# A change to a kernel

A Trainium2 kernel in Tile. Each change is traced through the code before it is run; then its result is given, and at the end why.

## The inputs

From the reference program:

~~~python
D_MODEL = 1024
BATCH = 1
SEQ = 2048
DEPTH = 1
EXPAND = 2
D_MIX = EXPAND * D_MODEL
D_CONV = D_MIX // 2
D_LRU = D_MIX - D_CONV
N_CONV_HEADS = 8
N_LRU_HEADS = 16
LRU_HEAD_DIM = D_LRU // N_LRU_HEADS
SHORT_CONV_WIDTH = 3
LRU_CONV_WIDTH = 4
RG_LRU_C = 8.0
RMS_EPS = 1e-6
IN_COLS = 4 * D_CONV + 2 * D_LRU
kernel_name = "hymba_shortconv_rglru_hybrid"
_drawn_inputs = setup_inputs
def setup_inputs(seed: int = 0) -> dict:
    key = jax.random.key(seed)
    ks = jax.random.split(key, 16)
    f32 = jnp.float32
    x = jax.random.normal(ks[0], (BATCH, SEQ, D_MODEL), f32)
    ln_g = 1.0 + 0.02 * jax.random.normal(ks[1], (D_MODEL,), f32)
    w_in = jax.random.normal(ks[2], (D_MODEL, IN_COLS), f32) * D_MODEL ** -0.5
    conv_w = jax.random.normal(ks[3], (SHORT_CONV_WIDTH, D_CONV), f32) * SHORT_CONV_WIDTH ** -0.5
    lru_conv_w = jax.random.normal(ks[4], (LRU_CONV_WIDTH, D_LRU), f32) * LRU_CONV_WIDTH ** -0.5
    lru_conv_b = 0.02 * jax.random.normal(ks[5], (D_LRU,), f32)
    w_a = jax.random.normal(ks[6], (N_LRU_HEADS, LRU_HEAD_DIM, LRU_HEAD_DIM), f32) * LRU_HEAD_DIM ** -0.5
    b_a = 0.02 * jax.random.normal(ks[7], (D_LRU,), f32)
    w_i = jax.random.normal(ks[8], (N_LRU_HEADS, LRU_HEAD_DIM, LRU_HEAD_DIM), f32) * LRU_HEAD_DIM ** -0.5
    b_i = 0.02 * jax.random.normal(ks[9], (D_LRU,), f32)
    a_init = jax.random.uniform(ks[10], (D_LRU,), f32, minval=0.9, maxval=0.999)
    lam = jnp.log(a_init) - jnp.log1p(-a_init)
    conv_out_g = 1.0 + 0.02 * jax.random.normal(ks[11], (D_CONV,), f32)
    lru_out_g = 1.0 + 0.02 * jax.random.normal(ks[12], (D_LRU,), f32)
    w_out = jax.random.normal(ks[13], (D_MIX, D_MODEL), f32) * D_MIX ** -0.5
    final_g = 1.0 + 0.02 * jax.random.normal(ks[14], (D_MODEL,), f32)
    return {"x": x, "ln_g": ln_g, "w_in": w_in, "conv_w": conv_w,
            "lru_conv_w": lru_conv_w, "lru_conv_b": lru_conv_b,
            "w_a": w_a, "b_a": b_a, "w_i": w_i, "b_i": b_i, "lam": lam,
            "conv_out_g": conv_out_g, "lru_out_g": lru_out_g,
            "w_out": w_out, "final_g": final_g}
def setup_inputs(seed=0):
    import zlib
    import numpy as np
    out = dict(_drawn_inputs(seed))
    spreads = {}
    factors = {'ln_g': 2.87,
     'b_a': 8.0,
     'b_i': 8.0,
     'conv_out_g': 32.34,
     'lru_out_g': 32.691,
     'final_g': 8.26,
     'lru_conv_b': 3.058}
    for name, (base, spread) in spreads.items():
        noise = np.random.default_rng([zlib.crc32(name.encode()), seed]).standard_normal(out[name].shape)
        drawn = base * np.exp(spread * noise) if base else spread * noise
        out[name] = __import__('jax').numpy.asarray(drawn.astype(out[name].dtype))
    for name, factor in factors.items():
        out[name] = (out[name] * factor).astype(out[name].dtype)
    return out
~~~

## The kernel

This version passes the check below.

~~~python
from contextlib import ExitStack
import numpy as np
import concourse.bass as bass
import concourse.bacc as bacc
import concourse.tile as tile
from concourse import mybir
from concourse.bass_utils import run_bass_kernel_spmd
from concourse.masks import make_identity
from concourse._compat import with_exitstack
F32 = mybir.dt.float32
F32R = mybir.dt.float32r
AF = mybir.ActivationFunctionType
ALU = mybir.AluOpType
P = 128
D = 1024
S = 2048
C = 512
NC = S // C
NB = C // P
KT = D // P
EPS = 1e-6
PE = mybir.EngineType.PE
R = 64
LN_G, CW, LW, LB, BA, BI, CG, LG = 0, 8, 32, 64, 72, 80, 88, 96
NPAR = 104
GB, GC, GX, GG, GLX, GLG = 0, 8, 16, 24, 32, 40
@with_exitstack
def hymba_kernel(ctx: ExitStack, tc: tile.TileContext, x, xt, w_in, par, lamc, w_gate, w_out, final_g, out):
    nc = tc.nc
    const = ctx.enter_context(tc.tile_pool(name="const", bufs=1))
    tp_ = ctx.enter_context(tc.tile_pool(name="tset", bufs=1))
    sp = ctx.enter_context(tc.tile_pool(name="sset", bufs=7))
    rawp = ctx.enter_context(tc.tile_pool(name="rawp", bufs=10))
    work = ctx.enter_context(tc.tile_pool(name="work", bufs=1))
    small = ctx.enter_context(tc.tile_pool(name="small", bufs=1))
    psu = ctx.enter_context(tc.tile_pool(name="psu", bufs=5, space=bass.MemoryType.PSUM))
    pss = ctx.enter_context(tc.tile_pool(name="pss", bufs=2, space=bass.MemoryType.PSUM))
    psn = ctx.enter_context(tc.tile_pool(name="psn", bufs=1, space=bass.MemoryType.PSUM))
    dram = ctx.enter_context(tc.tile_pool(name="dram", bufs=1, space=bass.MemoryType.DRAM))
    yd = [dram.tile([NB, P, 2 * KT, P], F32, name=f"yd{c}") for c in range(NC)]
    rsd = [dram.tile([NB, 3 * KT, P], F32, name=f"rsd{c}") for c in range(NC)]
    rsx = [dram.tile([NB, P], F32, name=f"rsx{c}") for c in range(2)]
    xnd = [dram.tile([KT, P, C], F32, name=f"xnd{c}") for c in range(2)]
    od = [dram.tile([P, D], F32, name=f"od{b}") for b in range(S // P)]
    def wt(tag, name, n=2 * C, dt=F32, bufs=1):
        return work.tile([P, n], dt, tag=tag, bufs=bufs, name=name)
    IG, O2 = 2, 3
    def piece(name):
        return rawp.tile([P, C], F32, tag="raw", name=name)
    xtags = [("o2", O2), ("o2", O2), ("o2", O2), ("ig", IG), ("ig", IG), ("t", 1), ("u", 1), ("r", 1)]
    x0 = [wt(tag, "x0", bufs=n) for tag, n in xtags]
    for b in range(NB):
        nc.sync.dma_start(x0[b], x[b * P:(b + 1) * P, :])
    pt = const.tile([P, NPAR], F32, name="pt")
    nc.scalar.dma_start(pt, par)
    ident = const.tile([P, P], F32, name="ident")
    make_identity(nc, ident)
    eps = const.tile([P, 1], F32, name="eps")
    nc.vector.memset(eps, EPS)
    warm = const.tile([P, 1], F32, name="warm")
    nc.scalar.activation(out=warm, in_=eps, func=AF.Sqrt)
    sel = const.tile([P, 3 * R], F32R, name="sel")
    nc.gpsimd.memset(sel.bitcast(F32), 0.0)
    nc.gpsimd.memset(sel.bitcast(F32)[:, R:R + 1], 1.0)
    nc.gpsimd.memset(sel.bitcast(F32)[:64, 2 * R:2 * R + 1], 1.0)
    nc.gpsimd.memset(sel.bitcast(F32)[64:, 2 * R + KT:2 * R + KT + 1], 1.0)
    inv_hd = const.tile([R, 1], F32, name="inv_hd")
    nc.vector.memset(inv_hd, 1.0 / 64)
    for i in range(2):
        nc.vector.memset(inv_hd[32 * i:32 * i + KT, :], 1.0 / 128)
    hx = const.tile([P, KT, 4], F32, name="hx")
    hp = const.tile([P, KT, 2], F32, name="hp")
    hl = const.tile([P, KT], F32, name="hl")
    klam = const.tile([P, KT], F32, name="klam")
    nklam = const.tile([P, KT], F32, name="nklam")
    def make_klam():
        lam = small.tile([P, KT], F32, tag="lam", name="lam")
        nc.sync.dma_start(lam, lamc)
        w = [small.tile([P, KT], F32, tag=f"kl{j}", name="kl") for j in range(4)]
        neg, s, s2, acc = w
        nc.vector.tensor_scalar(out=neg, in0=lam, scalar1=-1.0, scalar2=None, op0=ALU.mult)
        nc.vector.tensor_tensor(out=s, in0=lam, in1=neg, op=ALU.min)
        nc.scalar.activation(out=s, in_=s, func=AF.Exp)
        nc.vector.tensor_scalar(out=acc, in0=s, scalar1=2.0, scalar2=None, op0=ALU.add)
        nc.vector.reciprocal(out=acc, in_=acc)
        nc.vector.tensor_tensor(out=s, in0=s, in1=acc, op=ALU.mult)
        nc.vector.tensor_tensor(out=s2, in0=s, in1=s, op=ALU.mult)
        nc.vector.tensor_scalar(out=acc, in0=s2, scalar1=1.0 / 15, scalar2=1.0 / 13,
                                op0=ALU.mult, op1=ALU.add)
        for k in (11, 9, 7, 5, 3):
            nc.vector.tensor_tensor(out=acc, in0=acc, in1=s2, op=ALU.mult)
            nc.vector.tensor_scalar(out=acc, in0=acc, scalar1=1.0 / k, scalar2=None, op0=ALU.add)
        nc.vector.tensor_tensor(out=acc, in0=acc, in1=s2, op=ALU.mult)
        nc.vector.tensor_tensor(out=acc, in0=acc, in1=s, op=ALU.mult)
        nc.vector.tensor_tensor(out=acc, in0=acc, in1=s, op=ALU.add)
        nc.vector.tensor_scalar(out=neg, in0=neg, scalar1=0.0, scalar2=None, op0=ALU.max)
        nc.vector.scalar_tensor_tensor(out=acc, in0=acc, scalar=2.0, in1=neg,
                                       op0=ALU.mult, op1=ALU.add)
        nc.vector.tensor_scalar(out=nklam, in0=acc, scalar1=8.0, scalar2=None, op0=ALU.mult)
        nc.vector.tensor_scalar(out=klam, in0=acc, scalar1=-8.0, scalar2=None, op0=ALU.mult)
    fifo = []
    due = []
    def later(slots, f):
        due.append([slots, f])
    def tick():
        for item in due:
            item[0] -= 1
        now = [item for item in due if item[0] <= 0]
        due[:] = [item for item in due if item[0] > 0]
        for item in now:
            item[1]()
    def pop(n):
        n = max(n, -(-len(fifo) // 8))
        for _ in range(min(n, len(fifo))):
            fifo.pop(0)()
    def tt(out, a, b, op, eng=None):
        (eng or nc.vector).tensor_tensor(out=out, in0=a, in1=b, op=op)
    def split(v, hi, lo, eng):
        nc.scalar.copy(hi, v)
        tt(lo, v, hi.bitcast(F32), ALU.subtract, eng)
    def tmp():
        return small.tile([P, C], F32, tag="st", bufs=2, name="st")
    def s_groups(r, dst):
        a11, a12, a21, a22 = r
        t = {}
        def sp2(i, v, eng=None):
            hi = sp.tile([P, C], F32R, tag="sh", name="sh")
            lo = sp.tile([P, C], F32R, tag="sl", name="sl")
            dst[i] = (hi, lo)
            split(v, hi, lo, eng)
        def g1():
            t[1], t[2] = tmp(), tmp()
            tt(t[1], a21, a22, ALU.add)
            tt(t[2], t[1], a11, ALU.subtract)
            sp2(1, t[2])
        def g3():
            tt(a21, a11, a21, ALU.subtract)
            sp2(3, a21)
        def g5():
            tt(t[2], a12, t[2], ALU.subtract)
            sp2(5, t[2])
        return [lambda: sp2(0, a11, nc.gpsimd), g1, lambda: sp2(2, t[1]), g3,
                lambda: sp2(4, a12, nc.gpsimd), g5, lambda: sp2(6, a22, nc.gpsimd)]
    def t_groups(j, r, dst):
        t = {}
        def sp2(i, v, eng=None):
            hi = tp_.tile([P, C], F32R, tag=f"th{i}{j}", name="th")
            lo = tp_.tile([P, C], F32R, tag=f"tl{i}{j}", name="tl")
            dst[i, j] = (hi, lo)
            split(v, hi, lo, eng)
        def g1():
            b11, b12, b21, b22 = r
            t[1], t[2] = tmp(), tmp()
            tt(t[1], b12, b11, ALU.subtract)
            tt(t[2], b22, t[1], ALU.subtract)
            sp2(1, t[2])
        def g3():
            b11, b12, b21, b22 = r
            tt(b12, b22, b12, ALU.subtract)
            sp2(3, b12)
        def g6():
            b11, b12, b21, b22 = r
            tt(t[2], b21, t[2], ALU.subtract)
            sp2(6, t[2])
        return [lambda: sp2(0, r[0], nc.gpsimd), g1, lambda: sp2(2, t[1]), g3,
                lambda: sp2(4, r[2], nc.gpsimd), lambda: sp2(5, r[3], nc.gpsimd), g6]
    steps = [(kind, h, k) for h in range(2) for k in range(KT) for kind in "lab"]
    steps += [("o", ph, m) for ph in range(2) for m in range(KT)]
    cols = {"l": (GLX, GLG), "a": (GC, GX), "b": (GB, GG)}
    def set_of(n):
        kind, h, _ = steps[n]
        return h + (2 if kind == "o" else 0)
    def load_s(n):
        kind, h, k = steps[n]
        r = [piece("raw") for _ in range(4)]
        if kind != "o":
            for i in range(2):
                for q in range(2):
                    nc.sync.dma_start(r[2 * i + q], w_in[cols[kind][i] + k, q])
            return r
        for i in range(2):
            c, b = divmod(2 * k + i, NB)
            assert c < 2 or normed
            for q in range(2):
                zz, zr = r[2 * i + q].rearrange("p (k t) -> p k t", k=NB), piece("zr")
                k0 = (1 - h) * KT + q * NB
                nc.sync.dma_start(zz, yd[c][b, :, k0:k0 + NB, :])
                zr = zr.rearrange("p (k t) -> p k t", k=NB)
                if h == 1:
                    nc.sync.dma_start(zr, rsd[c][b:b + 1, k0:k0 + NB, :].broadcast_to((P, NB, P)))
                else:
                    nc.sync.dma_start(zr[:64], rsd[c][b:b + 1, k0:k0 + NB, :].broadcast_to((64, NB, P)))
                    k0 += KT
                    nc.sync.dma_start(zr[64:], rsd[c][b:b + 1, k0:k0 + NB, :].broadcast_to((64, NB, P)))
                tt(zz, zz, zr, ALU.mult)
        return r
    def load_t(s, j):
        r = [piece("traw") for _ in range(4)]
        for i in range(2):
            kt = j + i * NB
            for q in range(2):
                if s == 1:
                    src = xnd[q][kt]
                else:
                    k = kt + (3 - s) * KT
                    src = w_out[k * P:(k + 1) * P, q * C:(q + 1) * C]
                nc.sync.dma_start(r[2 * i + q], src)
        return r
    def rstd(rs, ss):
        nc.scalar.activation(out=rs, in_=ss, func=AF.Sqrt, scale=1.0 / D, bias=eps)
        nc.vector.reciprocal(out=rs, in_=rs)
    def norm_rows(b):
        junk = wt(("stA", "stB")[b % 2], "junk")
        ss = small.tile([P, 1], F32, tag="ss", bufs=4, name="ss")
        rs = small.tile([P, 1], F32, tag="rs", bufs=4, name="rs")
        nc.scalar.activation(out=junk, in_=x0[b], func=AF.Square, accum_out=ss)
        rstd(rs, ss)
        nc.vector.tensor_scalar(out=x0[b], in0=x0[b], scalar1=rs, scalar2=0.0,
                                op0=ALU.mult, op1=ALU.add)
    tpn = [0]
    def turn(c, kt, dst, spare=False):
        pool, tag = (psn, "norm") if spare else ((pss, "s"), (psu, "u"))[tpn[0] % 2]
        tp = pool.tile([P, C], F32, tag=tag, name="tp")
        for b in range(NB):
            nc.tensor.transpose(tp[:, b * P:(b + 1) * P], x0[c * NB + b][:, kt * P:(kt + 1) * P], ident)
        g = pt[:, LN_G + kt:LN_G + kt + 1]
        if tpn[0] % 2:
            nc.scalar.activation(out=dst, in_=tp, func=AF.Copy, scale=g)
        else:
            nc.vector.tensor_scalar(out=dst, in0=tp, scalar1=g, scalar2=None, op0=ALU.mult)
        tpn[0] += 1
    def second_sums():
        for c in range(2):
            ss = small.tile([P, NB], F32, tag="ss4", bufs=2, name="ss4")
            rs = small.tile([P, NB], F32, tag="rs4", bufs=2, name="rs4")
            for b in range(NB):
                def one(b=b, c=c, ss=ss):
                    t = wt(("stA", "stB")[b % 2], "xrow")
                    r0 = ((2 + c) * NB + b) * P
                    nc.sync.dma_start(t, x[r0:r0 + P, :])
                    nc.scalar.activation(out=t, in_=t, func=AF.Square, accum_out=ss[:, b:b + 1])
                yield one
            def last(c=c, ss=ss, rs=rs):
                rstd(rs, ss)
                nc.sync.dma_start(rsx[c].rearrange("b p -> p b"), rs)
            yield last
    def second_cols():
        for c in range(2):
            rb = [None]
            for kt in range(KT):
                def one(c=c, kt=kt, rb=rb):
                    if kt == 0:
                        rb[0] = small.tile([P, C], F32, tag="rb", name="rb")
                        nc.sync.dma_start(rb[0].rearrange("p (b q) -> p b q", b=NB),
                                          rsx[c].rearrange("(o b) p -> o b p", o=1).broadcast_to((P, NB, P)))
                    t = piece("xcol")
                    nc.sync.dma_start(t, xt[kt * P:(kt + 1) * P, (2 + c) * C:(3 + c) * C])
                    nc.vector.scalar_tensor_tensor(out=t, in0=t, scalar=pt[:, LN_G + kt:LN_G + kt + 1],
                                                   in1=rb[0], op0=ALU.mult, op1=ALU.mult)
                    nc.sync.dma_start(xnd[c][kt], t)
                yield one
    norm_ps = [None, 0]
    normed = []
    def head_norms(h):
        rs = small.tile([P, C], F32, tag="q1", name="hn")[:R]
        nc.scalar.activation(out=rs, in_=norm_ps[0], func=AF.Sqrt, scale=inv_hd, bias=eps[:R])
        nc.vector.reciprocal(out=rs, in_=rs)
        for i in range(2):
            nc.sync.dma_start(rsd[2 * h + i].rearrange("b h t -> h b t"),
                              rs[32 * i:32 * i + 3 * KT, :].rearrange("h (b t) -> h b t", b=NB))
    def head_sums(h, qh, ql, col, row):
        if norm_ps[1] == 0:
            norm_ps[0] = psn.tile([P, C], F32, tag="norm", name="norm_ps")[:R]
        for i in range(2):
            s0 = col - (32 * i + row)
            for q in (qh, ql):
                nc.tensor.matmul(norm_ps[0], sel[:, s0:s0 + R], q[:, i * C:(i + 1) * C],
                                 start=norm_ps[1] == 0, stop=norm_ps[1] == 8 * KT - 1)
                norm_ps[1] += 1
        if norm_ps[1] == 8 * KT:
            norm_ps[1] = 0
            head_norms(h)
            normed.extend([h] * h)
    def finish(h, kt, y, sil, q, gain, col, row):
        def f1():
            nc.vector.scalar_tensor_tensor(out=sil, in0=y, scalar=gain, in1=sil,
                                           op0=ALU.mult, op1=ALU.mult)
            for i in range(2):
                nc.sync.dma_start(yd[2 * h + i][:, :, kt, :].rearrange("b p t -> p b t"),
                                  sil[:, i * C:(i + 1) * C].rearrange("p (b t) -> p b t", b=NB))
        def f2():
            nc.scalar.activation(out=q, in_=y, func=AF.Square)
        def f3():
            qh, ql = wt("stA", "qh", dt=F32R), wt("stB", "ql", dt=F32R)
            nc.scalar.copy(qh, q)
            tt(ql, q, qh.bitcast(F32), ALU.subtract)
            later(3, lambda: head_sums(h, qh, ql, col, row))
        fifo.extend([f1, f2, f3])
    def silu(g):
        sg = [None]
        def f1():
            sg[0] = wt("ig", "sg", bufs=IG)
            nc.scalar.activation(out=sg[0], in_=g, func=AF.Sigmoid)
        def f2():
            tt(g, g, sg[0], ALU.mult, nc.gpsimd)
        fifo.extend([f1, f2])
    def load_gate_w(k):
        bd = piece("bd")[:, 0:2 * P].rearrange("p (h m) -> p h m", h=2)
        bh = small.tile([P, 2, P], F32R, tag="bh", name="bh")
        bl = small.tile([P, 2, P], F32R, tag="bl", name="bl")
        nc.sync.dma_start(bd, w_gate[k])
        nc.gpsimd.tensor_scalar(out=bh, in0=bd, scalar1=1.0, scalar2=0.0, op0=ALU.mult, op1=ALU.add)
        nc.gpsimd.tensor_tensor(out=bl, in0=bd, in1=bh.bitcast(F32), op=ALU.subtract)
        return bh, bl
    LO, HI = slice(0, 64), slice(64, P)
    N2 = 2 * C
    def lru(h, k):
        o1 = wt("o1", "xl", n=N2 + 4)
        g = wt("o2", "gl", bufs=O2)
        if h == 0:
            nc.gpsimd.memset(o1[:, 0:4], 0.0)
        else:
            nc.scalar.copy(o1[:, 0:4], hx[:, k, :])
        v = {}
        lw = [pt[:, LW + 8 * j + k:LW + 8 * j + k + 1] for j in range(4)]
        def c0():
            v["u"] = wt("u", "u")
            nc.scalar.activation(out=v["u"], in_=o1[:, 1:1 + N2], func=AF.Identity, scale=lw[0],
                                 bias=pt[:, LB + k:LB + k + 1])
        def cj(j):
            nc.vector.scalar_tensor_tensor(out=v["u"], in0=o1[:, 1 + j:1 + j + N2], scalar=lw[j],
                                           in1=v["u"], op0=ALU.mult, op1=ALU.add)
        def keep():
            if h == 0:
                nc.scalar.copy(hx[:, k, :], o1[:, N2:N2 + 4])
        def stack():
            u = v["u"]
            v["gw"] = load_gate_w(k)
            v["st"] = st = [wt("stA", "stA", dt=F32R), wt("stB", "stB", dt=F32R)]
            for j, (hi, lo) in enumerate(((LO, HI), (HI, LO))):
                nc.scalar.copy(st[j][hi], u[hi])
                tt(st[j][lo], u[hi], st[j][hi].bitcast(F32), ALU.subtract)
            later(3, lambda: gates(0))
            later(5, lambda: gates(1))
        def gates(i):
            sl = slice(i * C, (i + 1) * C)
            if i == 0:
                v["r"], v["i"] = wt("r", "r"), wt("ig", "i", bufs=IG)
            ps = []
            for j in range(2):
                ps.append(pss.tile([P, C], F32, tag="s", name="gate"))
                for n in range(2):
                    nc.tensor.matmul(ps[j], v["gw"][n][:, j, :], v["st"][j][:, sl],
                                     start=(n == 0), stop=(n == 1))
            for j, (hi, lo) in enumerate(((LO, HI), (HI, LO))):
                for g_, src, bias in ((v["r"], hi, BA), (v["i"], lo, BI)):
                    nc.scalar.activation(out=g_[hi, sl], in_=ps[j][src], func=AF.Sigmoid,
                                         bias=pt[src, bias + k:bias + k + 1])
            if i == 1:
                fifo.extend([s0, s1, s2, s3, s4, s5, s6])
        def s0():
            tt(v["u"], v["i"], v["u"], ALU.mult)
            v["T"] = wt("ig", "T", bufs=IG)
            nc.scalar.activation(out=v["T"], in_=v["r"], func=AF.Tanh, scale=nklam[:, k:k + 1])
        def s1():
            nc.scalar.activation(out=v["r"], in_=v["r"], func=AF.Exp, scale=klam[:, k:k + 1])
        def s2():
            v["q"] = wt("ig", "q", bufs=IG)
            nc.scalar.activation(out=v["q"], in_=v["r"], func=AF.Square)
        def s3():
            nc.vector.scalar_tensor_tensor(out=v["T"], in0=v["q"], scalar=1.0, in1=v["T"],
                                           op0=ALU.add, op1=ALU.mult)
        def s4():
            nc.scalar.activation(out=v["T"], in_=v["T"], func=AF.Sqrt)
        def s5():
            tt(v["u"], v["T"], v["u"], ALU.mult)
        def s6():
            r = v["r"]
            init = 0.0 if h == 0 else hl[:, k:k + 1]
            nc.vector.tensor_tensor_scan(out=r, data0=r, data1=v["u"], initial=init,
                                         op0=ALU.mult, op1=ALU.add)
            if h == 0:
                nc.vector.tensor_copy(hl[:, k:k + 1], r[:, N2 - 1:N2])
            finish(h, KT + k, r, g, v["u"], pt[:, LG + k:LG + k + 1], 2 * R, KT + k)
        def put(which, bank, other):
            dst = {11: o1[:, 4:4 + C], 12: o1[:, 4 + C:4 + N2], 21: g[:, 0:C], 22: g[:, C:N2]}[which]
            combine(dst, bank, other)
            if which == 12:
                fifo.extend([c0] + [lambda j=j: cj(j) for j in (1, 2, 3)] + [keep, stack])
            if which == 21:
                silu(g)
        return put
    def combine(dst, bank, other):
        if other is None:
            nc.scalar.copy(dst, bank)
        else:
            tt(dst, bank, other, ALU.add)
    tcur = {}
    def conv_a(h, k):
        p = wt("o1", "p", n=N2 + 4)
        xx = wt("o2", "xx", bufs=O2)
        if h == 0:
            nc.gpsimd.memset(p[:, 2:4], 0.0)
        else:
            nc.scalar.copy(p[:, 2:4], hp[:, k, :])
        cw = [pt[:, CW + 8 * j + k:CW + 8 * j + k + 1] for j in range(3)]
        def m0():
            tt(p[:, 4:4 + N2], p[:, 4:4 + N2], xx, ALU.mult)
        def m1():
            tcur["t"] = wt("t", "t")
            nc.scalar.activation(out=tcur["t"], in_=p[:, 2:2 + N2], func=AF.Copy, scale=cw[0])
        def mj(j):
            nc.vector.scalar_tensor_tensor(out=tcur["t"], in0=p[:, 2 + j:2 + j + N2], scalar=cw[j],
                                           in1=tcur["t"], op0=ALU.mult, op1=ALU.add)
        def keep():
            if h == 0:
                nc.scalar.copy(hp[:, k, :], p[:, 2 + N2:4 + N2])
        def put(which, bank, other):
            dst = {11: p[:, 4:4 + C], 12: p[:, 4 + C:4 + N2], 21: xx[:, 0:C], 22: xx[:, C:N2]}[which]
            combine(dst, bank, other)
            if which == 21:
                fifo[0:0] = [m0, m1, lambda: mj(1), lambda: mj(2), keep]
        return put
    def conv_b(h, k):
        t = tcur["t"]
        g = wt("o2", "gb", bufs=O2)
        def put(which, bank, other):
            if which == 11 and other is None:
                tt(t[:, 0:C], bank, t[:, 0:C], ALU.mult)
            elif which == 11 or which == 12:
                b = small.tile([P, C], F32, tag="rr", name="bb")
                combine(b, bank, other)
                sl = slice(0, C) if which == 11 else slice(C, N2)
                tt(t[:, sl], b, t[:, sl], ALU.mult)
            else:
                combine(g[:, 0:C] if which == 21 else g[:, C:N2], bank, other)
            if which == 21:
                silu(g)
                finish(h, k, t, g, t, pt[:, CG + k:CG + k + 1], R, k)
        return put
    fg = [None]
    def outp(ph, m):
        ob = [wt("o2", "ob", bufs=O2) for _ in range(2)]
        xr = [wt("ig", "xr", bufs=IG) for _ in range(2)]
        if ph == 1 and m == 0:
            fg[0] = wt("t", "fg")
            nc.sync.dma_start(fg[0], final_g.rearrange("(o d) -> o d", o=1).broadcast_to((P, D)))
        for i in range(2):
            tb = 2 * m + i
            nc.sync.dma_start(xr[i], x[tb * P:(tb + 1) * P, :] if ph == 0 else od[tb])
        def fin(i):
            tb = 2 * m + i
            if ph == 0:
                tt(xr[i], xr[i], ob[i], ALU.add, nc.gpsimd)
                nc.sync.dma_start(od[tb], xr[i])
                return
            last = m == KT - 1
            tt(ob[i], ob[i], xr[i], ALU.add, None if last else nc.gpsimd)
            ss = small.tile([P, 1], F32, tag="ss", bufs=4, name="ss")
            rs = small.tile([P, 1], F32, tag="rs", bufs=4, name="rs")
            nc.scalar.activation(out=xr[i], in_=ob[i], func=AF.Square, accum_out=ss)
            rstd(rs, ss)
            nc.vector.scalar_tensor_tensor(out=ob[i], in0=ob[i], scalar=rs, in1=fg[0],
                                           op0=ALU.mult, op1=ALU.mult)
            nc.sync.dma_start(out[tb * P:(tb + 1) * P, :], ob[i])
        def put(which, bank, other):
            i, d = which // 10 - 1, which % 10 - 1
            combine(ob[i][:, d * C:(d + 1) * C], bank, other)
            if which == 12:
                fin(0)
            if which == 21:
                fin(1)
        return put
    def mm(bank, S_, T_, i, j, start, stop, more=False):
        sh, sl = S_[i]
        th, tl = T_[i, j]
        js = slice(j * P, (j + 1) * P)
        for n, (a, b) in enumerate(((sh, th), (sh, tl), (sl, th))):
            nc.tensor.matmul(bank, a[:, js], b, start=start and n == 0, stop=stop and n == 2,
                             skip_group_check=more)
    def bank(s=False):
        if s:
            return pss.tile([P, C], F32, tag="s", name="bank")
        return psu.tile([P, C], F32, tag="u", name="bank")
    def sm(tag):
        return small.tile([P, C], F32, tag=tag, name=tag)
    T = {}
    Sn = {}
    raws = {}
    groups = {}
    consumer = {"l": lru, "a": conv_a, "b": conv_b, "o": outp}
    extra = []
    def load_next(n):
        if n < len(steps):
            raws[n] = load_s(n)
            Sn[n] = {}
            groups[n] = s_groups(raws[n], Sn[n])
    def prep(n, i):
        if n < len(steps):
            groups[n][i]()
    with tc.manual_schedule(engines={PE}):
        load_next(0)
        for b in range(NB, 2 * NB):
            nc.sync.dma_start(x0[b], x[b * P:(b + 1) * P, :])
        for b in range(NB):
            norm_rows(b)
        tr = [[None] * 4 for _ in range(NB)]
        Tg = [t_groups(j, tr[j], T) for j in range(NB)]
        for j in range(NB):
            for i in range(2):
                tr[j][2 * i] = piece("traw")
                turn(0, j + i * NB, tr[j][2 * i])
            if j == 0:
                prep(0, 0)
                prep(0, 4)
            Tg[j][0]()
            Tg[j][4]()
        for i in (1, 2, 3, 5, 6):
            prep(0, i)
        for b in range(NB, 2 * NB):
            norm_rows(b)
        make_klam()
        def turn1(j, i):
            tr[j][2 * i + 1] = piece("traw")
            turn(1, j + i * NB, tr[j][2 * i + 1], spare=j > 0)
        for n, (kind, h, k) in enumerate(steps):
            S_ = Sn[n]
            jm = n == 0 or set_of(n) != set_of(n - 1)
            new = n + 1 < len(steps) and set_of(n + 1) != set_of(n)
            put = consumer[kind](h, k)
            if jm:
                bk = {}
                if n == 0:
                    extra += list(second_sums()) + list(second_cols())
                    turn1(0, 0)
                    turn1(0, 1)
                    for i in (0, 4):
                        bk[i] = bank()
                    for j in range(NB):
                        for i in (0, 4):
                            mm(bk[i], S_, T, i, j, j == 0, j == NB - 1)
                    order = (1, 2, 3, 5, 6)
                else:
                    order = range(7)
                for j in range(NB):
                    if n == 0:
                        for i in (1, 2, 3, 5, 6):
                            Tg[j][i]()
                    else:
                        if j == 0:
                            prep(n, 6)
                            Tg[0][6]()
                        else:
                            for i in range(7):
                                Tg[j][i]()
                        if j + 1 < NB:
                            Tg[j + 1] = t_groups(j + 1, load_t(set_of(n), j + 1), T)
                    if j == 2:
                        load_next(n + 1)
                    if j == 3:
                        for i in range(6):
                            prep(n + 1, i)
                    tick()
                    for i in order:
                        if j == 0:
                            bk[i] = bank(s=i in (2, 3))
                        mm(bk[i], S_, T, i, j, j == 0, j == NB - 1)
                        if n == 0 and j + 1 < NB and i in (2, 5):
                            turn1(j + 1, i // 5)
                        if j == NB - 1 and i == order[0]:
                            q1, u2, rr = sm("q1"), sm("u2"), sm("rr")
                            nc.scalar.copy(q1, bk[0])
                    if j < NB - 1:
                        pop(2)
                tt(u2, bk[1], q1, ALU.add)
                tt(rr, bk[2], u2, ALU.add)
                tt(u2, bk[3], u2, ALU.add)
                put(11, bk[4], q1)
                put(22, bk[3], rr)
                put(12, bk[5], rr)
                put(21, bk[6], u2)
                load_next(n + 2)
                continue
            bk = [None] * 4
            for s in range(7):
                if s == 0:
                    prep(n, 6)
                elif n + 1 < len(steps):
                    prep(n + 1, s - 1)
                if new:
                    if s == 0:
                        T2 = {}
                        Tg = [None] * NB
                        Tg[0] = t_groups(0, load_t(set_of(n + 1), 0), T2)
                    else:
                        Tg[0][s - 1]()
                if s == 1 and not (n + 2 < len(steps) and set_of(n + 1) != set_of(n)):
                    load_next(n + 2)
                tick()
                i = s if s < 4 else {4: 0, 5: 2, 6: 3}[s]
                if s < 4:
                    bk[s] = bank()
                for j in range(NB):
                    mm(bk[i], S_, T, s, j, s < 4 and j == 0, j == NB - 1, s > 3)
                if s == 0:
                    q1 = sm("q1")
                    nc.scalar.copy(q1, bk[0])
                elif s == 1:
                    u2 = sm("u2")
                    tt(u2, bk[1], q1, ALU.add)
                elif s == 2:
                    rr = sm("rr")
                    tt(rr, bk[2], u2, ALU.add)
                elif s == 3:
                    put(22, bk[3], rr)
                elif s == 4:
                    put(11, bk[0], None)
                elif s == 5:
                    put(12, bk[2], u2)
                else:
                    put(21, bk[3], u2)
                pop(3)
                if extra and s % 2 and n > 0:
                    extra.pop(0)()
            if new:
                T = T2
        while fifo or due:
            tick()
            pop(8)
_OUT_SHAPE = (1, S, D)
def _columns(a):
    a = np.asarray(a).reshape(-1, KT, P)
    return a.transpose(2, 0, 1).reshape(P, -1)
def kernel(**inputs):
    a = {k: np.ascontiguousarray(v) for k, v in inputs.items()}
    w_in = a["w_in"].reshape(2, KT // 2, P, 6 * KT, P).transpose(3, 0, 2, 1, 4).reshape(6 * KT, 2, P, C)
    wa, wi = a["w_a"], a["w_i"]
    even = (np.arange(2 * KT) % 2 == 0)[:, None, None]
    gate = np.concatenate([np.where(even, wa, wi), np.where(even, wi, wa)], axis=2)
    gate = np.concatenate([gate, gate], axis=1)
    bi = a["b_i"].reshape(KT, 2, 64)[:, ::-1]
    par = np.concatenate([_columns(v) for v in (
        a["ln_g"], a["conv_w"], a["lru_conv_w"], a["lru_conv_b"], a["b_a"], bi,
        a["conv_out_g"], a["lru_out_g"])], axis=1)
    host = {
        "x": a["x"].reshape(S, D),
        "xt": a["x"].reshape(S, D).T,
        "w_in": w_in,
        "par": par,
        "lam": _columns(a["lam"]),
        "w_gate": gate.reshape(KT, 2, P, P).transpose(0, 2, 1, 3),
        "w_out": a["w_out"],
        "final_g": a["final_g"],
    }
    nc = bacc.Bacc("TRN2", target_bir_lowering=False, num_devices=1,
                   dynamic_dma_scratch_size=1024)
    arrays, args = {}, []
    for name, v in host.items():
        v = np.ascontiguousarray(v)
        arrays[f"in_{name}_dram"] = v
        args.append(nc.dram_tensor(f"in_{name}_dram", v.shape, mybir.dt.from_np(v.dtype),
                                   kind="ExternalInput").ap())
    args.append(nc.dram_tensor("out_0_dram", (S, D), F32, kind="ExternalOutput").ap())
    with tile.TileContext(nc) as tc:
        hymba_kernel(tc, *args)
    r = run_bass_kernel_spmd(nc, [arrays], core_ids=[0])
    return r.results[0]["out_0_dram"].reshape(_OUT_SHAPE)
~~~

## The check

Each version is built for the chip and then run in the instruction-level simulator with its race detector on. The run must end, and the outputs must be finite and agree with the reference within bounds. A version can fail by a data race, a semaphore race, a deadlock, NaN or inf, wrong values, a read of memory that it has not written, or a refusal by the build. The simulator fills memory that was never written with NaN and refuses most reads of bytes that still belong to an earlier tile. Tile gives a tile its slot at its first write; tiles of one tag take their slots in the order in which the code first writes them, while other ready work may be reordered; a deadlock over slots is found when the kernel is built.

## Change 1, to the kernel above

~~~diff
--- before.py
+++ after.py
@@ -27,11 +27,11 @@
 @with_exitstack
 def hymba_kernel(ctx: ExitStack, tc: tile.TileContext, x, xt, w_in, par, lamc, w_gate, w_out, final_g, out):
     nc = tc.nc
-    const = ctx.enter_context(tc.tile_pool(name="const", bufs=1))
     tp_ = ctx.enter_context(tc.tile_pool(name="tset", bufs=1))
     sp = ctx.enter_context(tc.tile_pool(name="sset", bufs=7))
-    rawp = ctx.enter_context(tc.tile_pool(name="rawp", bufs=10))
+    rawp = ctx.enter_context(tc.tile_pool(name="rawp", bufs=8))
     work = ctx.enter_context(tc.tile_pool(name="work", bufs=1))
+    const = ctx.enter_context(tc.tile_pool(name="const", bufs=1))
     small = ctx.enter_context(tc.tile_pool(name="small", bufs=1))
     psu = ctx.enter_context(tc.tile_pool(name="psu", bufs=5, space=bass.MemoryType.PSUM))
     pss = ctx.enter_context(tc.tile_pool(name="pss", bufs=2, space=bass.MemoryType.PSUM))
@@ -41,10 +41,11 @@
     rsd = [dram.tile([NB, 3 * KT, P], F32, name=f"rsd{c}") for c in range(NC)]
     rsx = [dram.tile([NB, P], F32, name=f"rsx{c}") for c in range(2)]
     xnd = [dram.tile([KT, P, C], F32, name=f"xnd{c}") for c in range(2)]
+    sd = [dram.tile([7, P, 2, C], F32, name=f"sd{n}") for n in range(3 * KT)]
     od = [dram.tile([P, D], F32, name=f"od{b}") for b in range(S // P)]
     def wt(tag, name, n=2 * C, dt=F32, bufs=1):
         return work.tile([P, n], dt, tag=tag, bufs=bufs, name=name)
-    IG, O2 = 2, 3
+    IG, O2, HL = 2, 3, 4
     def piece(name):
         return rawp.tile([P, C], F32, tag="raw", name=name)
     xtags = [("o2", O2), ("o2", O2), ("o2", O2), ("ig", IG), ("ig", IG), ("t", 1), ("u", 1), ("r", 1)]
@@ -96,7 +97,7 @@
         nc.vector.tensor_scalar(out=neg, in0=neg, scalar1=0.0, scalar2=None, op0=ALU.max)
         nc.vector.scalar_tensor_tensor(out=acc, in0=acc, scalar=2.0, in1=neg,
                                        op0=ALU.mult, op1=ALU.add)
-        nc.vector.tensor_scalar(out=nklam, in0=acc, scalar1=8.0, scalar2=None, op0=ALU.mult)
+        nc.vector.tensor_scalar(out=nklam, in0=acc, scalar1=4.0, scalar2=None, op0=ALU.mult)
         nc.vector.tensor_scalar(out=klam, in0=acc, scalar1=-8.0, scalar2=None, op0=ALU.mult)
     fifo = []
     due = []
@@ -120,14 +121,18 @@
         tt(lo, v, hi.bitcast(F32), ALU.subtract, eng)
     def tmp():
         return small.tile([P, C], F32, tag="st", bufs=2, name="st")
-    def s_groups(r, dst):
+    def s_tile(dst, i):
+        t = sp.tile([P, 2, C], F32R, tag="s", name="s")
+        dst[i] = (t[:, 0, :], t[:, 1, :])
+        return t
+    def s_groups(n, r, dst):
         a11, a12, a21, a22 = r
         t = {}
         def sp2(i, v, eng=None):
-            hi = sp.tile([P, C], F32R, tag="sh", name="sh")
-            lo = sp.tile([P, C], F32R, tag="sl", name="sl")
-            dst[i] = (hi, lo)
-            split(v, hi, lo, eng)
+            tile_ = s_tile(dst, i)
+            split(v, tile_[:, 0, :], tile_[:, 1, :], eng)
+            if n < 3 * KT:
+                nc.sync.dma_start(sd[n][i], tile_.bitcast(F32))
         def g1():
             t[1], t[2] = tmp(), tmp()
             tt(t[1], a21, a22, ALU.add)
@@ -141,6 +146,11 @@
             sp2(5, t[2])
         return [lambda: sp2(0, a11, nc.gpsimd), g1, lambda: sp2(2, t[1]), g3,
                 lambda: sp2(4, a12, nc.gpsimd), g5, lambda: sp2(6, a22, nc.gpsimd)]
+    def s_loads(n, dst):
+        def one(i):
+            tile_ = s_tile(dst, i)
+            nc.sync.dma_start(tile_.bitcast(F32), sd[n - 3 * KT][i])
+        return [lambda i=i: one(i) for i in range(7)]
     def t_groups(j, r, dst):
         t = {}
         def sp2(i, v, eng=None):
@@ -210,7 +220,7 @@
         nc.scalar.activation(out=rs, in_=ss, func=AF.Sqrt, scale=1.0 / D, bias=eps)
         nc.vector.reciprocal(out=rs, in_=rs)
     def norm_rows(b):
-        junk = wt(("stA", "stB")[b % 2], "junk")
+        junk = wt("hl", "junk", bufs=HL)
         ss = small.tile([P, 1], F32, tag="ss", bufs=4, name="ss")
         rs = small.tile([P, 1], F32, tag="rs", bufs=4, name="rs")
         nc.scalar.activation(out=junk, in_=x0[b], func=AF.Square, accum_out=ss)
@@ -235,7 +245,7 @@
             rs = small.tile([P, NB], F32, tag="rs4", bufs=2, name="rs4")
             for b in range(NB):
                 def one(b=b, c=c, ss=ss):
-                    t = wt(("stA", "stB")[b % 2], "xrow")
+                    t = wt("hl", "xrow", bufs=HL)
                     r0 = ((2 + c) * NB + b) * P
                     nc.sync.dma_start(t, x[r0:r0 + P, :])
                     nc.scalar.activation(out=t, in_=t, func=AF.Square, accum_out=ss[:, b:b + 1])
@@ -249,8 +259,8 @@
             rb = [None]
             for kt in range(KT):
                 def one(c=c, kt=kt, rb=rb):
-                    if kt == 0:
-                        rb[0] = small.tile([P, C], F32, tag="rb", name="rb")
+                    if True:
+                        rb[0] = piece("rb")
                         nc.sync.dma_start(rb[0].rearrange("p (b q) -> p b q", b=NB),
                                           rsx[c].rearrange("(o b) p -> o b p", o=1).broadcast_to((P, NB, P)))
                     t = piece("xcol")
@@ -262,7 +272,7 @@
     norm_ps = [None, 0]
     normed = []
     def head_norms(h):
-        rs = small.tile([P, C], F32, tag="q1", name="hn")[:R]
+        rs = piece("hn")[:R]
         nc.scalar.activation(out=rs, in_=norm_ps[0], func=AF.Sqrt, scale=inv_hd, bias=eps[:R])
         nc.vector.reciprocal(out=rs, in_=rs)
         for i in range(2):
@@ -291,10 +301,10 @@
         def f2():
             nc.scalar.activation(out=q, in_=y, func=AF.Square)
         def f3():
-            qh, ql = wt("stA", "qh", dt=F32R), wt("stB", "ql", dt=F32R)
+            qh, ql = wt("hl", "qh", dt=F32R, bufs=HL), wt("hl", "ql", dt=F32R, bufs=HL)
             nc.scalar.copy(qh, q)
             tt(ql, q, qh.bitcast(F32), ALU.subtract)
-            later(3, lambda: head_sums(h, qh, ql, col, row))
+            later(7, lambda: head_sums(h, qh, ql, col, row))
         fifo.extend([f1, f2, f3])
     def silu(g):
         sg = [None]
@@ -336,12 +346,12 @@
         def stack():
             u = v["u"]
             v["gw"] = load_gate_w(k)
-            v["st"] = st = [wt("stA", "stA", dt=F32R), wt("stB", "stB", dt=F32R)]
+            v["st"] = st = [wt("hl", "st", dt=F32R, bufs=HL) for _ in range(2)]
             for j, (hi, lo) in enumerate(((LO, HI), (HI, LO))):
                 nc.scalar.copy(st[j][hi], u[hi])
                 tt(st[j][lo], u[hi], st[j][hi].bitcast(F32), ALU.subtract)
-            later(3, lambda: gates(0))
-            later(5, lambda: gates(1))
+            later(8, lambda: gates(0))
+            later(9, lambda: gates(1))
         def gates(i):
             sl = slice(i * C, (i + 1) * C)
             if i == 0:
@@ -357,7 +367,7 @@
                     nc.scalar.activation(out=g_[hi, sl], in_=ps[j][src], func=AF.Sigmoid,
                                          bias=pt[src, bias + k:bias + k + 1])
             if i == 1:
-                fifo.extend([s0, s1, s2, s3, s4, s5, s6])
+                fifo.extend([s0, s1, s2, s3, s4, s6])
         def s0():
             tt(v["u"], v["i"], v["u"], ALU.mult)
             v["T"] = wt("ig", "T", bufs=IG)
@@ -365,14 +375,11 @@
         def s1():
             nc.scalar.activation(out=v["r"], in_=v["r"], func=AF.Exp, scale=klam[:, k:k + 1])
         def s2():
-            v["q"] = wt("ig", "q", bufs=IG)
-            nc.scalar.activation(out=v["q"], in_=v["r"], func=AF.Square)
+            nc.scalar.activation(out=v["T"], in_=v["T"], func=AF.Sqrt)
         def s3():
-            nc.vector.scalar_tensor_tensor(out=v["T"], in0=v["q"], scalar=1.0, in1=v["T"],
+            nc.vector.scalar_tensor_tensor(out=v["u"], in0=v["r"], scalar=1.0, in1=v["u"],
                                            op0=ALU.add, op1=ALU.mult)
         def s4():
-            nc.scalar.activation(out=v["T"], in_=v["T"], func=AF.Sqrt)
-        def s5():
             tt(v["u"], v["T"], v["u"], ALU.mult)
         def s6():
             r = v["r"]
@@ -381,7 +388,7 @@
                                          op0=ALU.mult, op1=ALU.add)
             if h == 0:
                 nc.vector.tensor_copy(hl[:, k:k + 1], r[:, N2 - 1:N2])
-            finish(h, KT + k, r, g, v["u"], pt[:, LG + k:LG + k + 1], 2 * R, KT + k)
+            finish(h, KT + k, r, g, r, pt[:, LG + k:LG + k + 1], 2 * R, KT + k)
         def put(which, bank, other):
             dst = {11: o1[:, 4:4 + C], 12: o1[:, 4 + C:4 + N2], 21: g[:, 0:C], 22: g[:, C:N2]}[which]
             combine(dst, bank, other)
@@ -422,16 +429,17 @@
                 fifo[0:0] = [m0, m1, lambda: mj(1), lambda: mj(2), keep]
         return put
     def conv_b(h, k):
-        t = tcur["t"]
         g = wt("o2", "gb", bufs=O2)
         def put(which, bank, other):
-            if which == 11 and other is None:
-                tt(t[:, 0:C], bank, t[:, 0:C], ALU.mult)
-            elif which == 11 or which == 12:
-                b = small.tile([P, C], F32, tag="rr", name="bb")
-                combine(b, bank, other)
-                sl = slice(0, C) if which == 11 else slice(C, N2)
-                tt(t[:, sl], b, t[:, sl], ALU.mult)
+            t = tcur["t"]
+            if which == 11:
+                tt(other, bank, other, ALU.add)
+                tt(t[:, 0:C], other, t[:, 0:C], ALU.mult)
+            elif which == 12 and other is None:
+                tt(t[:, C:N2], bank, t[:, C:N2], ALU.mult)
+            elif which == 12:
+                tt(other, bank, other, ALU.add)
+                tt(t[:, C:N2], other, t[:, C:N2], ALU.mult)
             else:
                 combine(g[:, 0:C] if which == 21 else g[:, C:N2], bank, other)
             if which == 21:
@@ -486,15 +494,16 @@
         return small.tile([P, C], F32, tag=tag, name=tag)
     T = {}
     Sn = {}
-    raws = {}
     groups = {}
     consumer = {"l": lru, "a": conv_a, "b": conv_b, "o": outp}
     extra = []
     def load_next(n):
         if n < len(steps):
-            raws[n] = load_s(n)
             Sn[n] = {}
-            groups[n] = s_groups(raws[n], Sn[n])
+            if set_of(n) == 1:
+                groups[n] = s_loads(n, Sn[n])
+            else:
+                groups[n] = s_groups(n, load_s(n), Sn[n])
     def prep(n, i):
         if n < len(steps):
             groups[n][i]()
@@ -523,13 +532,17 @@
         def turn1(j, i):
             tr[j][2 * i + 1] = piece("traw")
             turn(1, j + i * NB, tr[j][2 * i + 1], spare=j > 0)
+        ORDER = (0, 1, 3, 2, 4, 5, 6)
+        pend = None
         for n, (kind, h, k) in enumerate(steps):
             S_ = Sn[n]
             jm = n == 0 or set_of(n) != set_of(n - 1)
-            new = n + 1 < len(steps) and set_of(n + 1) != set_of(n)
+            last = n + 1 == len(steps)
+            new = not last and set_of(n + 1) != set_of(n)
             put = consumer[kind](h, k)
             if jm:
                 bk = {}
+                order = ORDER
                 if n == 0:
                     extra += list(second_sums()) + list(second_cols())
                     turn1(0, 0)
@@ -539,26 +552,24 @@
                     for j in range(NB):
                         for i in (0, 4):
                             mm(bk[i], S_, T, i, j, j == 0, j == NB - 1)
-                    order = (1, 2, 3, 5, 6)
-                else:
-                    order = range(7)
+                    order = (1, 3, 2, 5, 6)
                 for j in range(NB):
                     if n == 0:
-                        for i in (1, 2, 3, 5, 6):
+                        for i in order:
                             Tg[j][i]()
                     else:
                         if j == 0:
                             prep(n, 6)
                             Tg[0][6]()
                         else:
-                            for i in range(7):
+                            for i in order:
                                 Tg[j][i]()
                         if j + 1 < NB:
                             Tg[j + 1] = t_groups(j + 1, load_t(set_of(n), j + 1), T)
                     if j == 2:
                         load_next(n + 1)
                     if j == 3:
-                        for i in range(6):
+                        for i in ORDER[:6]:
                             prep(n + 1, i)
                     tick()
                     for i in order:
@@ -581,49 +592,62 @@
                 put(21, bk[6], u2)
                 load_next(n + 2)
                 continue
-            bk = [None] * 4
-            for s in range(7):
+            bk = {}
+            for s in range(8 if new or last else 7):
+                i = (0, 6, 1, 3, 2, 4, 5, 6)[s]
                 if s == 0:
                     prep(n, 6)
-                elif n + 1 < len(steps):
-                    prep(n + 1, s - 1)
+                elif not last and s < 7:
+                    prep(n + 1, ORDER[s - 1])
                 if new:
                     if s == 0:
                         T2 = {}
                         Tg = [None] * NB
                         Tg[0] = t_groups(0, load_t(set_of(n + 1), 0), T2)
-                    else:
-                        Tg[0][s - 1]()
-                if s == 1 and not (n + 2 < len(steps) and set_of(n + 1) != set_of(n)):
+                    elif s == 1:
+                        Tg[0][0]()
+                    elif s > 2:
+                        Tg[0][ORDER[s - 2]]()
+                if s == 1 and not new:
                     load_next(n + 2)
                 tick()
-                i = s if s < 4 else {4: 0, 5: 2, 6: 3}[s]
-                if s < 4:
-                    bk[s] = bank()
-                for j in range(NB):
-                    mm(bk[i], S_, T, s, j, s < 4 and j == 0, j == NB - 1, s > 3)
-                if s == 0:
-                    q1 = sm("q1")
-                    nc.scalar.copy(q1, bk[0])
-                elif s == 1:
-                    u2 = sm("u2")
-                    tt(u2, bk[1], q1, ALU.add)
-                elif s == 2:
-                    rr = sm("rr")
-                    tt(rr, bk[2], u2, ALU.add)
-                elif s == 3:
-                    put(22, bk[3], rr)
-                elif s == 4:
-                    put(11, bk[0], None)
-                elif s == 5:
-                    put(12, bk[2], u2)
+                if s == 1:
+                    if pend is not None:
+                        S6, B, put0, u20 = pend
+                        for j in range(NB):
+                            mm(B, S6, T, 6, j, False, j == NB - 1, True)
+                        put0(21, B, u20)
+                        pend = None
                 else:
-                    put(21, bk[3], u2)
+                    b = {0: "A", 1: "A", 2: "A", 5: "A", 3: "B", 6: "B", 4: "C"}[i]
+                    first = b not in bk
+                    if first:
+                        bk[b] = bank()
+                    for j in range(NB):
+                        mm(bk[b], S_, T, i, j, first and j == 0, j == NB - 1, not first)
+                    if i == 0:
+                        q1 = sm("q1")
+                        nc.scalar.copy(q1, bk["A"])
+                    elif i == 1:
+                        u2 = sm("u2")
+                        nc.scalar.copy(u2, bk["A"])
+                    elif i == 2:
+                        rr = sm("rr")
+                        nc.scalar.copy(rr, bk["A"])
+                        put(22, bk["B"], rr)
+                    elif i == 4:
+                        put(11, bk["C"], q1)
+                    elif i == 5:
+                        put(12, bk["A"], None)
+                    elif i == 6:
+                        put(21, bk["B"], u2)
                 pop(3)
                 if extra and s % 2 and n > 0:
                     extra.pop(0)()
             if new:
                 T = T2
+            elif not last:
+                pend = (S_, bk["B"], put, u2)
         while fifo or due:
             tick()
             pop(8)
~~~

### Trace

1. The hunks in order.
 - The `const` pool opens later, and `rawp` goes from `bufs=10` to `bufs=8`.
 - New DRAM `sd`; new constant `HL` = 4.
 - `nklam` uses 4.0 instead of 8.0.
 - The S tiles become `[P, 2, C]` under one tag `s`. They are stored to `sd` for n < 24 and reloaded by `s_loads` for set 1.
 - `stA`/`stB` become tag `hl` with four slots (norm rows, `xrow`, `qh`/`ql`, gate stacks).
 - `rb` and `hn` become pieces of tag `raw`.
 - The delays become 7, 8 and 9.
 - The LRU square-root chain is rewritten, and `q` of `finish` becomes `r`.
 - `conv_b` reads `tcur["t"]` inside `put` and adds in place into `other`.
 - `load_next` picks `s_loads` for set 1.
 - Product order becomes `ORDER`; banks are A, B, C; M6 of a step is deferred through `pend`; boundary steps get eight slots.

2. Space, in bytes per partition.
 - After the change: T set 7·4·2·2048 = 114688; S set 7·4096 = 28672; raw 8·2048 = 16384.
 - Work: o1 4128, o2 12288, ig 8192, t/u/r 12288, hl 16384, together 53280.
 - Small: st 4096, q1/u2/rr 6144, bh/bl 2048, small columns about 544, together 12832. Const is about 2080.
 - The total is 227936. Against 229376 less `dynamic_dma_scratch_size=1024`, that is 228352, if that argument is the whole carveout. It fits with a few hundred bytes to spare. The earlier total was about 225888.
 - PSUM is still 5 + 2 + 1 = 8 banks, the count the Trainium skill's PSUM page gives.

3. LRU arithmetic. With x = 8·softplus·r, `T` = tanh(x/2) = (1−a)/(1+a), where a = exp(−x) is left in `r` by `s1`. `s2` takes sqrt(T), `s3` forms (a+1)·u, and `s4` multiplies. The result is sqrt((1−a)(1+a))·u = sqrt(1−a²)·u, as before. `f2` squares `r` in place, after `f1` and the `hl` copy have read it. Closed.

4. Strassen sums.
 - Bank A holds M0, then +M1 (copied to `u2`), then +M2 (`rr`), then +M5.
 - B holds M3, later +M6. C holds M4.
 - `put(22, B, rr)`, `put(11, C, q1)`, `put(12, A, None)` and `put(21, B, u2)` give the same four quadrants.
 - Only the first product in a bank has `start`, so a later one adds. Each copy out is ordered by Tile before the next PE write. Closed.

5. Does the deferred M6 still find its operands? `pend` keeps `S_`, B and `u2`. In step n+1, slot 0 does `prep(n+1, 6)`, the seventh S tile after S6 of n, so it waits until one of the seven S tiles before it is released. The M0 matmuls of slot 0 read S0, not S6, so PE passes. The next `u2` is written at slot 2. Boundary steps run M6 themselves at s=7, before `T = T2`. Closed.

6. `conv_b`: the preceding `conv_a`'s `put(21)` at s=1 prepends m0, m1, mj(1); `pop(3)` runs them in that slot, so `tcur["t"]` exists before `put(11)` at s=5. `conv_b` is never a boundary-entry step, so its `which == 12` always gets `other` None. Closed.

7. `hl` slots: `f3` tiles are released 7 ticks on, stack tiles at 9. An `f3` before a stack thus has its `head_sums` on PE before `gates(0)`. Four slots hold one pair of each, and an `xrow` frees itself without PE. For set boundaries, a stack at slot 0 of an `a` step puts gates at slots 1 and 2 of `b`, ahead of the seven banks of the next `jm` step. Closed.

8. `raw` slots, steady state. At s=1 the four raws of n+1 and four of n+2 fill 8. `bd`, `rb` and `xcol` then wait for `g3` of n+1 at s=3, which frees a11 and a21 and depends on PE only up to M3 of step n. In output steps the last `zr` waits likewise. Set 1 takes no raw pieces for S. Closed.

9. `raw` slots, start-up. Is 8 enough there? In order of first write:
 - `load_next(0)` writes four pieces.
 - The loop `for j in range(NB): for i in range(2): tr[j][2 * i] = piece("traw")` with NB = 4 writes eight more: tr[0][0], tr[0][2], tr[1][0], tr[1][2], and so on to tr[3][2].
 - After the four raws and j = 0, 1, all 8 slots are taken.
 - The four raws are released by `prep(0, i)` for all seven i. The seven S slots are free, so those can run ahead, and j = 2, 3 get the four slots.

10. Now all 8 slots hold tr[j][0] and tr[j][2] for j = 0..3. Has any been released? `Tg[j][0]()` and `Tg[j][4]()` split r[0] and r[2], but they are not the last readers. In `t_groups`, `g1` does `tt(t[1], b12, b11, ALU.subtract)`, which reads b11 = tr[j][0]. `g6` does `tt(t[2], b21, t[2], ALU.subtract)`, which reads b21 = tr[j][2] and needs t[2] = b22 − t[1]. Both therefore need b12 and b22, that is tr[j][1] and tr[j][3].

11. Those come from `turn1`: `tr[j][2 * i + 1] = piece("traw")`, same tag `raw`, called first as `turn1(0, 0)`. Its first write, the copy out of the transpose, is the thirteenth piece and needs a ninth slot.
 - It waits for some tr[j][0] or tr[j][2] to be released. tr[0][0] waits for `g1` of j=0, which reads tr[0][1], the very tile that is waiting. For j = 1..3 the partners are later still in the tag's order.
 - No other piece is live that could free a slot. Reordering cannot help, since the cycle consists of data dependencies and slots.

12. Check against 10 in the earlier code: 8 held plus tr[0][1] and tr[0][3] is exactly 10. Then `Tg[0]` runs through index 6 and frees four for j=1. The start-up needs ten, and the diff leaves its `turn` and `turn1` calls as they were.

13. Weighing: the arithmetic, banks, deferred product and `hl` delays hold. Space is tight but adds up to fit. The cycle of steps 9 to 11 holds on every schedule and is met while slots are assigned, before anything runs. The forecast is a deadlock over tag `raw` at `turn1(0, 0)`, found at build.

Verdict before the run: it deadlocks (chance of passing: 4 in 100).

### Result

The version deadlocked.

~~~text
DeadlockException: Deadlock detected!
Tile p_711 (needed by I-713, InstMemset from kernel.py::410) is waiting for a slot of tag 'o1' of pool 'work' (bufs=1); all of that tag's slots are held by xl_396.
Tile traw_403 (needed by I-409, InstTensorScalarPtr from kernel.py::240) is waiting for a slot of tag 'raw' of pool 'rawp' (bufs=8); all of that tag's slots are held by traw_215, traw_222, traw_245, traw_252, traw_267, traw_274, traw_289, traw_296.
If the tiles on a line above must be live at the same time, raise bufs= for their tag or give some of them another tag.
  line 688, in kernel: with tile.TileContext(nc) as tc:
~~~

## Trying a fix

Steps 9 to 11 found this: `traw_403` is the copy of `turn1(0, 0)`, and the eight holders of tag `raw` are the even `tr[j]` pieces; `p_711` behind `xl_396` on `o1` only follows. The odd pieces need slots elsewhere; the few hundred spare bytes hold none, while `hl` idles through step 0.

~~~diff
--- before.py
+++ after.py
@@ -531,5 +531,5 @@
         make_klam()
         def turn1(j, i):
-            tr[j][2 * i + 1] = piece("traw")
+            tr[j][2 * i + 1] = wt("hl", "traw", bufs=HL)[:, 0:C]
             turn(1, j + i * NB, tr[j][2 * i + 1], spare=j > 0)
         ORDER = (0, 1, 3, 2, 4, 5, 6)
~~~

The eight even pieces fill `raw`, and the odd ones take two `hl` slots per j, after the `junk` tiles and before any stack or `xrow`. Each `Tg[j]` then has all four inputs and frees them. Four `hl` slots cover two values of j, and space stays 227936 bytes. The risk lies in what the first fault hid: S tiles reloaded from `sd`, and slot order around the deferred product. Chance of passing: 77 in 100.

The patched version passed the check.

The run confirms the patch: with the `turn1` pieces in `hl` the build ends and the outputs agree; the patched version was not run on a chip. It cures the fault and keeps every part of the change. It gives up little, since `hl` has no other tile to serve during the first step. By the code, `raw` could instead be given a ninth slot if the few hundred spare bytes were raised to 2048; that was not run.

## Why change 1 failed

The rule that decides it is that a slot is reused only after its holder's last reader, and the message and the code both show it: a split of `tr[0][0]` leaves `g1` still to read it, with a partner from the same tag. Before the change, `bufs=10` left two slots beyond the eight held pieces, so both partners of the first group could be written and the group then freed all four.

On a chip. The build stops while the instructions are being ordered, so no program exists and nothing reaches a chip.

The trace in hindsight. Two statements are off, though neither touches the forecast. Step 10 says that both readers need b12 and b22, but `tt(t[1], b12, b11, ALU.subtract)`, the last reader of b11, needs only b12. Step 12's "The start-up needs ten" is therefore one too many: by the code, `tr[0][1]` alone lets `tr[0][0]` go, so nine slots would do (not run). Steps 9 to 11 decided it. Step 2's total of 227936 also recounts; whether it fits rested on a guess about `dynamic_dma_scratch_size`, and the patched version, which has the same slot sizes, settles that it fits. The lines of steps 3 to 8 all stand in the patched version, with `hl` also holding the `turn1` pieces, so its pass clears them for this check. No second fault showed.

To carry over. When a change lowers `bufs` of a shared tag, count the start-up tiles whose last reader also needs a later tile of that tag; the held tiles plus the partners that free the first of them must fit, whatever the steady-state loop needs.
